# A change to a kernel

A Trainium2 kernel in raw Bass. Each change is traced through the code before it is run; then its result is given, and at the end why.

## The inputs

From the reference program:

~~~python
D_MODEL = 2048
BATCH = 1
SEQ = 256
DEPTH = 1
ATT_HEADS = 16
ATT_KV_HEADS = 2
HEAD_DIM = 64
ATT_WIDTH = ATT_HEADS * HEAD_DIM
KV_WIDTH = ATT_KV_HEADS * HEAD_DIM
GROUP = ATT_HEADS // ATT_KV_HEADS
WINDOW = 128
BLOCK = 128
ROT_DIM = HEAD_DIM // 4
ROPE_THETA = 500000.0
HG_HEADS = 8
HG_EXPAND = 128
HG_HEAD_V = 128
HG_F_WIDTH = HG_HEADS * HG_EXPAND
HG_V_WIDTH = HG_HEADS * HG_HEAD_V
CHUNK = 64
N_LB = DEPTH + 1
FFN_HIDDEN = ((8 * D_MODEL // 3 + 255) // 256) * 256
N_MOD = 6
IN_COLS = ATT_WIDTH + 2 * KV_WIDTH + 2 * HG_F_WIDTH + 2 * HG_V_WIDTH + 2 * D_MODEL
EPS = 1e-6
MIX_WIDTH = D_MODEL
HEAD_DIM_2 = 128
ATTN_WIDTH = MIX_WIDTH // 2
ATTN_HEADS = ATTN_WIDTH // HEAD_DIM_2
POOL_WIDTH = MIX_WIDTH - ATTN_WIDTH
POOL_WINDOWS = (2, 4, 8, 16)
POOL_GROUPS = len(POOL_WINDOWS)
POOL_GROUP_WIDTH = POOL_WIDTH // POOL_GROUPS
IN_WIDTH = 3 * ATTN_WIDTH + POOL_WIDTH
MOBA_BLOCK = 256
MOBA_TOPK = 3
Q_CHUNK = 64
REL_BUCKETS = 32
REL_MAX_DIST = 1024
NEG = -1e30
def setup_inputs(seed=0):
    out = dict(first_inputs(seed))
    for name, value in second_inputs(seed + 1).items():
        if name != "x":
            out[name + "_2"] = value
    return out
def setup_inputs(seed=0):
    import zlib
    import numpy as np
    out = dict(_drawn_inputs(seed))
    spreads = {}
    factors = {'attn_sinks': 2.972,
     'hg_lower_bounds': 3.87,
     'hg_norm': 3.149,
     'attn_norm_g_2': 5.415,
     'q_norm_g_2': 8.0,
     'k_norm_g_2': 8.0,
     'ffn_norm_g_2': 4.986,
     'conv_b_2': 8.0}
    for name, (base, spread) in spreads.items():
        noise = np.random.default_rng([zlib.crc32(name.encode()), seed]).standard_normal(out[name].shape)
        drawn = base * np.exp(spread * noise) if base else spread * noise
        out[name] = __import__('jax').numpy.asarray(drawn.astype(out[name].dtype))
    for name, factor in factors.items():
        out[name] = (out[name] * factor).astype(out[name].dtype)
    return out
~~~

## The kernel

This version passes the check below. Parts that the changes do not touch are left out, as marked.

~~~python
import math
import numpy as np
import concourse.bass as bass
from concourse import mybir
from contextlib import ExitStack
F32 = mybir.dt.float32
R32 = mybir.dt.float32r
BF16 = mybir.dt.bfloat16
I32 = mybir.dt.int32
ALU = mybir.AluOpType
ACT = mybir.ActivationFunctionType
AX = mybir.AxisListType
# ... lines 13 to 31 left out
KC = 4
# ... lines 33 to 118 left out
def two_block_kernel(nc, xT, params, cons, level_in, count_in, hot_in, rel_bias, pos, w_ada, w_in, w_attn, w_hgrn, w_out,
                     w_ffn_in, w_ffn_out, w_in2, pool_w, w_out2, w_up, w_down, out, stop_after=None):
    ctx = ExitStack()
    with ctx:
# ... lines 123 to 154 left out
        X = place("X", [P, DT, 2 * S], R32)
# ... lines 156 to 158 left out
        REG = (cursor[0] + 63) // 64 * 64 + 96
        KB = 1024
# ... lines 161 to 212 left out
        sq = place("sq", [P, DT, S], at=REG + 48 * KB)
# ... lines 214 to 259 left out
        sq_ready, ss_ready, rs_ready, nrm_full, nrm_hi, nrm_out = [sem(n) for n in
            ("sq_ready", "ss_ready", "rs_ready", "nrm_full", "nrm_hi", "nrm_out")]
# ... lines 262 to 264 left out
        pair_acc, quarter_acc = sem("pair_acc"), sem("quarter_acc")
# ... lines 266 to 268 left out
        SH = {n: sem("hg_" + n) for n in ("act", "prep", "ln", "cp", "d", "exp", "pr", "ma", "o", "oo", "sq", "ss", "rs", "full", "hi", "lo", "lbm", "lbe", "s", "vx", "m", "mo", "lr", "g1", "g2", "k", "cum", "pq", "rk", "nm")}
        S2 = {n: sem("a2_" + n) for n in ("sq", "ss", "rs", "qk", "vt", "vo", "row", "rowo", "dr", "hk", "s", "mx", "e",
# ... lines 271 to 276 left out
        def wide(W, k0, kt, c0, step=0):
            return (W.rearrange("(k p) n -> p k n", p=P), k0, kt, c0, step)
# ... lines 279 to 283 left out
        jobs = [
            Job("qkv", 1, [wide(w_in, 4 * q, 4, c0) for q in range(4) for c0 in (KA * P, 0, CW, 2 * CW, 3 * CW)]),
# ... lines 286 to 296 left out
            Job("in2q", 2, [wide(w_in2, 0, DT, 0, 2 * CW), wide(w_in2, 0, DT, CW, 2 * CW)], by_k=True),
# ... lines 298 to 320 left out
        J = {j.name: j for j in jobs}
# ... lines 322 to 374 left out
        def w_src(j, i, q):
            g, c = j.where[q]
            W, k0, kt, c0, step = j.groups[g]
            c = j.korder[c] if j.korder else c
            return W[:, k0 + c * KC:k0 + (c + 1) * KC, ds(c0 + i * step, CW)]
# ... lines 380 to 416 left out
        def pooled(eng, step, g, pads):
# ... lines 418 to 423 left out
            for _ in range(g + 1):
                step(eng.tensor_tensor(dst[:, :, 2 * width - 1:], src[:, :, 2 * width - 1:],
                                       src[:, :, width - 1:PW - width], ALU.add))
# ... lines 427 to 438 left out
        def _(sp):
# ... lines 440 to 460 left out
            def load_slow(j, i, kk):
                n, slots = SLOW[j.name][0], slow_w[j.name]
                k, s = DT * n + 4 * i + kk, kk % len(slots)
                if is_first(i) and kk == 0:
                    sp.wait_ge(ada_mm, j.m0 + j.iters * j.blocks)
                    sp.wait_ge(gate_used, J["hg"].a0 + J["hg"].iters * len(J["hg"].ada))
                if kk >= len(slots) or not is_first(i):
# ... lines 468 to 471 left out
                sp.dma_start(slots[s][:, :], ada_v[:, ds(4 * i + kk, 1), c0:c0 + GATE_CB].rearrange("p k n -> p (k n)")
# ... lines 473 to 516 left out
        def _(pool):
# ... lines 518 to 523 left out
            if runs("in2q"):
# ... lines 525 to 546 left out
        def _(act):
# ... lines 548 to 569 left out
            def job(j, after=None, side=None, funcs=None, peel=False):
                if funcs:
                    act.preload_act_table(funcs)
                def turn(j, i, final):
                    for p in range(j.n):
                        nxt = ahead(j, i, p, final)
                        if nxt and not split_late(j, p, final):
                            high(j, i, p)
                        if side:
                            side(i, p, final)
                        if p in j.ends and j.next is None and final and p == j.n - 1:
                            for t in range(2):
                                act.wait_ge(pe_chunk, chunks_done(j, i, j.ends[p]) + t)
                                nc.scalar.activation(half[:, bank_of(j, j.ends[p]) // 2, t, :],
                                                     psg[:, bank_of(j, j.ends[p]) + t, CW:2 * CW], ACT.Copy
                                                     ).then_inc(half_ready, 1)
                        elif p in j.ends:
                            g = j.ends[p]
                            take_half(j, i, g)
                            if after:
                                after(i, g)
                all_turns(act, j, turn, peel)
            nrm = [0]
            def norm_stats(src, sqb, extra=None, qs=range(4)):
                k = nrm[0]
                for q in qs:
                    if extra:
                        extra(q)
                    nc.scalar.activation(sqb[:, 4 * q:4 * q + 4, :], src[:, 4 * q:4 * q + 4, :], ACT.Square
                                         ).then_inc(sq_ready, 1)
# ... lines 600 to 603 left out
            def early_squares(sqb, stored):
                def after(i, g):
                    if i == 1 and g in (0, 2):
                        stored(i, g)
                        for q in ((0, 1) if g == 0 else (2,)):
                            nc.scalar.activation(sqb[:, 4 * q:4 * q + 4, :], y[:, 4 * q:4 * q + 4, :], ACT.Square
                                                 ).then_inc(sq_ready, 1)
# ... lines 611 to 628 left out
            def rows_out(b):
                act.wait_ge(stage_used, 4 * b + 4)
                if b:
                    act.wait_ge(ada_mm, b)
                nc.scalar.activation(rows[:, :], pss[:, 2 + b % 2, :], ACT.Copy).then_inc(row_out, 1)
            def first_squares(q):
                nc.scalar.activation(sq1[:, 4 * q:4 * q + 4, :], x1[:, 4 * q:4 * q + 4, :], ACT.Square).then_inc(sq_ready, 1)
# ... lines 636 to 639 left out
            rows_out(0)
# ... lines 641 to 643 left out
            act.wait_ge(S1["trig"], 2)
            nc.scalar.activation(sink_[:, :], red[:, :], ACT.Sin).then_inc(S1["tab"], 1)
            nc.scalar.activation(cosk[:, :], turn_[:, :], ACT.Sin).then_inc(S1["tab"], 1)
            def first_operand(q):
                act.wait_ge(mod_ready, q + 1)
                for t in range(4 * q, 4 * q + 4):
                    ins = nc.scalar.activation(X[:, t, 0:S], x1[:, t, :], ACT.Identity, scale=coef[:, 0, t:t + 1],
                                               bias=mod[:, t:t + 1])
                ins.then_inc(nrm_hi, 1)
            rows_out(1)
            first_operand(0)
            split_first(0, 1, 2, 3)
            def load(p):
                act.wait_ge(raw_used, landing(jobs[0], 0, p) - RING + 1)
                nc.scalar.dma_start(raw[:, slot_of(jobs[0], p), :, :], w_src(*ahead(jobs[0], 0, p, True))
                                    ).then_inc(landed[slot_of(jobs[0], p)], 16)
            for p in range(3):
                load(p)
            if runs("qkv"):
# ... lines 663 to 677 stand in the diff
                        act.wait_ge(S1["vt"], 1)
                        for b in range(4):
                            g = pss[:, 3, 0:S].rearrange("p (a g d) -> p g a d", a=2, g=2)[:, b // 2]
                            ins = nc.scalar.activation(v4[:, b, :, :], g, ACT.Copy)
                        ins.then_inc(S1["vo"], 1)
                job(J["qkv"], after, side)
                act.wait_ge(S1["dup"], 2)
                for b in range(4):
                    g = b // 2
                    ins = nc.scalar.activation(kd4[:, b, :], pss[:, 1, g * S:(g + 1) * S], ACT.Copy)
                ins.then_inc(S1["dupo"], 1)
            def one(a):
                return a.rearrange("p a s -> p (a s)")
            def head_inputs(h):
                nc.scalar.activation(hg_l[:, :], one(proj[:, ds(4 * h + HF, 1), :]), ACT.Ln, bias=eps_col[:, 1:2]
                                     ).then_inc(SH["ln"], 1)
                nc.scalar.activation(hg_q[:, :], one(proj[:, ds(4 * h + HQ, 1), :]), ACT.Copy)
                nc.scalar.activation(hg_v[:, :], one(proj[:, ds(4 * h + HI, 1), :]), ACT.Copy).then_inc(SH["cp"], 1)
            def head_decay(h):
# ... lines 697 to 708 left out
            def head_side(h, p, begins, ends, turns_, o_turn=6):
# ... lines 710 to 726 left out
                if p == o_turn:
# ... lines 728 to 731 left out
                    nc.scalar.activation(o_sq[:, :], pss[:, 0, 0:S], ACT.Square).then_inc(SH["sq"], 1)
# ... lines 733 to 825 left out
            def swiglu_after(j, tb, sb, fb, k0):
                def after(i, g):
# ... lines 828 to 830 left out
                    else:
                        act.wait_ge(full_ready, k0 + i + 1)
# ... lines 833 to 835 left out
            def conv_after(j, k0):
                def after(i, g):
                    act.wait_ge(rows_unit, 2 * (k0 + i) + g + 1)
# ... lines 839 to 846 left out
                    if g == 0:
                        act.wait_ge(SC["acc"], 2 * (k0 + i) + 1)
                        nc.scalar.activation(csg[:, :, :], cacc[:, 0, :, :], ACT.Silu).then_inc(gate_ready, 1)
                    else:
                        act.wait_ge(full_ready, 30 + k0 + i + 1)
# ... lines 852 to 854 left out
            if runs("out"):
# ... lines 856 to 860 left out
                for n, (a, b) in enumerate(MIX_PARTS):
                    act.wait_ge(y_ready, n + 1)
                    nc.scalar.activation(sq[:, a:b, :], x_res[:, a:b, :], ACT.Square).then_inc(sq_ready, 1)
# ... lines 864 to 868 left out
                for t in range(DT):
                    act.wait_ge(nrm_full, t + 1)
                    nc.scalar.activation(X[:, t, 0:S], sq_mix[:, t, :], ACT.Identity, bias=mod[:, 3 * DT + t:3 * DT + t + 1]
# ... lines 872 to 876 left out
                act.preload_act_table_set("natural_log_exp_and_others")
                job(J["dn1b"], None, pair_squares(J["dn1b"], sq_ffn, lambda i, g: act.wait_ge(add_done, 4 * i + g + 1)))
                act.wait_ge(add_done, 8)
                pair_square(sq_ffn, y, 14)
                high(J["dn1b"], J["dn1b"].iters - 1, J["dn1b"].n - 1)
                row_rstd()
            def two_high(n):
                act.wait_ge(y_ready, 5 + n + 1)
                for t in range(2 * n, 2 * n + 2):
                    ins = nc.scalar.activation(X[:, t, 0:S], x_res[:, t, :], ACT.Copy, scale=P_("attn_norm_g_2", t, t + 1))
                ins.then_inc(nrm_hi, 1)
            def two_squares(q):
                act.wait_ge(y_ready, 5 + 2 * q + 2)
                nc.scalar.activation(sq[:, 4 * q:4 * q + 4, :], x_res[:, 4 * q:4 * q + 4, :], ACT.Square
                                     ).then_inc(sq_ready, 1)
            if runs("in2q"):
                for n in range(4):
                    two_high(n)
                def side(i, p, final):
# ... lines 896 to 902 stand in the diff
                    t8 = slice(8 * n, 8 * n + 8)
                    if p == 0:
                        act.wait_ge(S2["unit"], 2 * n + 2)
                        nc.scalar.activation(sq2[:, t8, :], proj2[:, t8, :], ACT.Square).then_inc(S2["sq"], 1)
                    if p == 3:
                        act.wait_ge(S2["ss"], n + 1)
                        link(nc.scalar.activation(flat3(sq2[:, t8, :]), flat3(pss[:, :, :]), ACT.Ln,
                                                  scale=1.0 / P, bias=eps_col[:, 0:1]))
                        nc.scalar.activation(sq2[:, t8, :], sq2[:, t8, :], ACT.Exp, scale=-0.5).then_inc(S2["rs"], 1)
                def exponentials(b):
                    act.wait_ge(S2["mx"], b + 1)
                    for hh in range(4):
                        nc.scalar.activation(probs2[:, hh, 0:P], pss[:, hh, 0:P], ACT.Exp, bias=negm2[:, 0, hh:hh + 1],
                                             accum_out=den2[:, 0, hh:hh + 1])
                        nc.scalar.activation(probs2[:, hh, P:3 * P], pss[:, hh, P:3 * P], ACT.Exp,
                                             bias=negm2[:, 1, hh:hh + 1], accum_out=den2[:, 1, hh:hh + 1]
                                             ).then_inc(S2["e"], 1)
                def turned_probs(b):
                    act.wait_ge(S2["pt"], b + 1)
# ... lines 922 to 966 left out
            if runs("out2"):
                def pair_high(t):
                    for a in range(2):
                        o = PAR["ffn_norm_g_2"][0] + a
                        ins = nc.scalar.activation(X[:, ds(t + a, 1), 0:S].rearrange("p a s -> p (a s)"),
# ... lines 972 to 999 left out
        def _(dve):
# ... lines 1001 to 1015 left out
            def take_sum(j, i, g, dst):
                b = bank_of(j, g)
                dve.wait_ge(half_ready, group_no(j, i, g) + 1)
                if j.name == "qkv" and g >= 5:
                    here(nc.vector.tensor_tensor(dst, dst, half[:, b // 2, :, :], ALU.add))
                    nc.vector.tensor_tensor(dst, psg[:, b:b + 2, 0:CW], dst, ALU.add).then_inc(ps_free, 1)
                    return
                nc.vector.tensor_tensor(dst, psg[:, b:b + 2, 0:CW], half[:, b // 2, :, :], ALU.add).then_inc(ps_free, 1)
            def last_tiles(j, g):
                b = bank_of(j, g)
                for t in range(2):
                    d = x_res[:, 14 + t, :]
                    dve.wait_ge(half_ready, group_no(j, j.iters - 1, g) + t + 1)
                    nc.vector.tensor_tensor(t_g[:, t, :], psg[:, b + t, 0:CW], half[:, b // 2, t, :], ALU.add
                                            ).then_inc(add_done, 1)
                    dve.wait_ge(add_done, 24 + 2 * t)
                    nc.vector.tensor_tensor(d, d, t_g[:, t, :], ALU.add).then_inc(add_done, 1)
            def gate_step(j, i, k):
                accs, slots = GATES[j.name]
                s, b, kk = k % j.ring, k // DT, k % DT
                ck, acc = P_("c", kk, kk + 1), accs[b]
                if kk >= 1:
# ... lines 1038 to 1041 left out
                if kk == 0:
                    ins = nc.vector.tensor_scalar(acc[:, :], slots[s][:, :], ck, None, ALU.mult)
                else:
                    ins = nc.vector.scalar_tensor_tensor(acc[:, :], slots[s][:, :], ck, acc[:, :], ALU.mult, ALU.add)
                ins.then_inc(gate_used, 1)
            def slow_step(j, i, kk):
                n = SLOW[j.name][0]
                k = DT * n + 4 * i + kk
                ck = par[:, ds(4 * i + kk + PAR["c"][0], 1)]
                slots = slow_w[j.name]
                s = kk % len(slots)
                dve.wait_ge(slow_in[j.name][s], 16 * (kk // len(slots) + 1) + i * (64 // len(slots)))
                if is_first(i) and kk == 0:
                    dve.wait_ge(ada_mm, j.m0 + j.iters * j.blocks)
                    ins = nc.vector.tensor_scalar(slow_acc[:, :], slots[s][:, :], ck, None, ALU.mult)
                else:
                    dve.wait_ge(slow_used, k)
                    ins = nc.vector.scalar_tensor_tensor(slow_acc[:, :], slots[s][:, :], ck, slow_acc[:, :], ALU.mult, ALU.add)
                ins.then_inc(slow_used, 1)
            def gate_result(m, b=0):
                dve.wait_ge(ada_mm, m + 1)
                nc.vector.tensor_tensor(mod[:, ds(m * 4, 4)], pss[:, 3, 504 - 8 * b:512 - 8 * b:2],
                                        par[:, ds(m * 4 + PAR["b_ada"][0], 4)], ALU.add).then_inc(ada_out, 1)
# ... lines 1065 to 1069 left out
            def job(j, dest, after=None, side=None, peel=False):
                def turn(j, i, final):
                    for p in range(j.n):
                        nxt = ahead(j, i, p, final)
                        if nxt and not split_late(j, p, final):
                            low(j, i, p)
                        if j.ada and p == (14 if j.name == "hg" else 3) and not is_first(i):
                            gate_result(j.m0 + j.blocks * i - 1)
                        if j.name in LATE and p == 3 and is_first(i):
                            gate_result(J[LATE[j.name]].m0 + J[LATE[j.name]].iters * J[LATE[j.name]].blocks - 1)
                        for b in range(j.blocks):
                            if sum_at(j, b) is not None and p == sum_at(j, b) + 1:
                                gate_result(j.m0 + j.blocks * i + b, j.name == "hg")
                        for k, a in enumerate(j.ada):
                            if a == p:
                                gate_step(j, i, k)
                        if j.slow and p in SLOW[j.name][1]:
                            slow_step(j, i, SLOW[j.name][1].index(p))
                        if p == 3 and is_first(i) and j.prev is not None and j.prev.slow:
                            gate_result(j.prev.m0 + j.prev.iters * j.prev.blocks)
                        early = j.name == "m1" and is_first(i) and p == 9
                        if early:
                            take_sum(j, i, j.ends[p], dest(i, j.ends[p]))
                        if side:
                            side(i, p, final)
                        if p in j.ends and j.next is None and final and p == j.n - 1:
                            last_tiles(j, j.ends[p])
                        elif p in j.ends:
                            g = j.ends[p]
                            if not early:
                                take_sum(j, i, g, dest(i, g))
                            if after:
                                after(i, g)
                all_turns(dve, j, turn, peel or bool(j.ada or j.slow or (j.prev is not None and j.prev.slow)))
                if j.name == "out":
                    gate_result(j.m0 + j.iters * j.blocks - 1)
# ... lines 1106 to 1121 left out
            def first_result(b):
                t0 = 4 * FIRST_BLOCKS[b]
                dve.wait_ge(ada_mm, b + 1)
                nc.vector.tensor_tensor(mod[:, t0:t0 + 4], pss[:, 0, 8 * b:8 * b + 8:2], P_("b_ada", t0, t0 + 4), ALU.add
                                        ).then_inc(ada_out, 1)
                dve.wait_ge(ada_out, b + 1)
            def first_scale(q):
                first_result(2 * q)
                t0 = 4 * q
                here(nc.vector.scalar_tensor_tensor(coef[:, 0, t0:t0 + 4], mod[:, DT + t0:DT + t0 + 4], 1.0,
                                                    P_("g_pre_mix", t0, t0 + 4), ALU.add, ALU.mult))
            def first_shift(q):
                first_result(2 * q + 1)
                dve.sem_inc(mod_ready, 1)
            def first_full(q):
                for t in range(4 * q, 4 * q + 4):
                    ins = nc.vector.tensor_scalar(sq1[:, t, :], x1[:, t, :], coef[:, 0, t:t + 1], mod[:, t:t + 1], ALU.mult, ALU.add)
                here(ins)
            def first_low(q):
                t = slice(4 * q, 4 * q + 4)
                dve.wait_ge(nrm_hi, q + 1)
                nc.vector.tensor_tensor(X[:, t, S:2 * S], sq1[:, t, :], X[:, t, 0:S].bitcast(F32), ALU.subtract
                                        ).then_inc(nrm_out, 1)
            def first_quarter(q):
                first_shift(q)
                first_full(q)
                first_low(q)
# ... lines 1149 to 1157 left out
            here(nc.vector.tensor_scalar(turn_[:, :], ang[:, :], 1.0 / (2 * math.pi), 12582912.0, ALU.mult, ALU.add))
# ... lines 1159 to 1162 left out
            for cc in (c1, c2, c3):
                here(nc.vector.scalar_tensor_tensor(ang[:, :], turn_[:, :], -cc, ang[:, :], ALU.mult, ALU.add))
# ... lines 1165 to 1167 left out
            nc.vector.tensor_scalar(turn_[:, :], turn_[:, :], math.pi / 2, None, ALU.add).then_inc(S1["trig"], 1)
            M = lambda k: mod[:, k * DT:(k + 1) * DT]
            def unit_x():
                dve.wait_ge(rs_ready, 1)
                for q in range(4):
                    t = slice(4 * q, 4 * q + 4)
                    here(nc.vector.tensor_tensor(x1[:, t, :], x1[:, t, :], mid(rstd[:, :], 4), ALU.mult))
            def bounds():
                dve.wait_ge(SH["lbe"], 1)
                here(nc.vector.tensor_tensor(lbc[:, 3, :], lbc[:, 1, :], lbc[:, 2, :], ALU.add))
                here(nc.vector.reciprocal(lbc[:, 3, :], lbc[:, 3, :]))
                here(nc.vector.tensor_tensor(lbc[:, 4, :], lbc[:, 1, :], lbc[:, 3, :], ALU.mult))
                here(nc.vector.tensor_scalar(lbc[:, 5, :], lbc[:, 4, :], -1.0, 1.0, ALU.mult, ALU.add))
                dve.wait_ge(S1["tab"], 2)
                here(nc.vector.tensor_scalar(cosq[:, :], cosk[:, :], HD1 ** -0.5, None, ALU.mult))
                here(nc.vector.tensor_scalar(sinq[:, :], sink_[:, :], HD1 ** -0.5, None, ALU.mult))
            first_scale(0)
            unit_x()
            first_quarter(0)
            split_first(0, 1, 2, 3)
            rsn[0] += 1
# ... lines 1189 to 1197 stand in the diff
                        bounds()
                    if p == 18:
                        here(nc.vector.tensor_tensor(kr[:, :], proj[:, KA, :], cosk[:, :], ALU.mult))
                        dve.wait_ge(S1["swap"], 1)
                        here(nc.vector.tensor_tensor(ang[:, :], pss[:, 0, 0:S], sink_[:, :], ALU.mult))
                        nc.vector.tensor_tensor(kr[:, :], kr[:, :], ang[:, :], ALU.add).then_inc(S1["kr"], 1)
                job(J["qkv"], lambda i, g: proj[:, KA:KA + 2, :] if g % 5 == 0 else proj[:, 2 * (g % 5) - 2:2 * (g % 5), :], after, side)
                first_result(8)
            cum = decay[:, 6, :]
            def head_begin(h):
                dve.wait_ge(SH["ln"], h + 1)
                nc.vector.tensor_scalar(hg_k[:, :], proj[:, ds(4 * h + HF, 1), :].rearrange("p a s -> p (a s)"), -1.0, 1.0,
                                        ALU.mult, ALU.add).then_inc(SH["k"], 1)
                nc.vector.tensor_tensor_scan(cum, C_("chunk_scan"), hg_l[:, :], 0.0, ALU.mult, ALU.add).then_inc(SH["cum"], 1)
                dve.wait_ge(SH["cum"], h + 1)
                for n, m in enumerate(LEVELS):
                    b4 = cum.rearrange("p (n t m) -> p n t m", t=2, m=m)
                    d4 = decay[:, n, :].rearrange("p (n t m) -> p n t m", t=2, m=m)
                    ref = b4[:, :, 0, m - 1:m].broadcast_to((P, S // (2 * m), m))
# ... lines 1217 to 1235 left out
            def head_scores(h):
# ... lines 1237 to 1241 left out
                nc.vector.tensor_reduce(s_in[:, :, :], masked[:, :, :, :].rearrange("p l a t -> p a t l"), AX.X, ALU.add
# ... lines 1243 to 1266 left out
            if runs("hg"):
                SN = 7
                sn = [0]
                def side(b, p, final):
# ... lines 1271 to 1279 left out
                    if p == 1:
# ... lines 1281 to 1285 left out
                        nc.vector.tensor_tensor(qr[:, :, :], q_cos[:, :, :], q_sin[:, :, :], ALU.add).then_inc(S1["qr"], 1)
                    if p == 5:
                        dve.wait_ge(S1["s"], b + 1)
                        nc.vector.tensor_reduce(mx[:, 0, :], pss[:, :, 0:P], AX.X, ALU.max)
                        step(nc.vector.tensor_reduce(mx[:, 1, :], pss[:, :, P:3 * P], AX.X, ALU.max))
                        step(nc.vector.tensor_tensor(mx1[:, :, :], mx[:, :, :], mid(sk, 2), ALU.max))
                        step(nc.vector.tensor_scalar(negm[:, :, :], mx1[:, :, :], -1.0, None, ALU.mult))
                        nc.vector.tensor_tensor(es[:, :, :], negm[:, :, :], mid(sk, 2), ALU.add).then_inc(S1["mx"], 1)
                    if p == 8:
                        dve.wait_ge(S1["es"], b + 1)
                        step(nc.vector.tensor_tensor(den[:, :, :], den[:, :, :], es[:, :, :], ALU.add))
# ... lines 1297 to 1305 left out
                def after(i, g):
                    if g == 2:
                        dve.wait_ge(SH["act"], 3 * i + 2)
                        for a in range(2):
                            t = proj[:, ds(8 * i + HF + 4 * a, 1), :]
                            ins = nc.vector.tensor_scalar(t, t, lbc[:, 5, ds(2 * i + a, 1)], lbc[:, 4, ds(2 * i + a, 1)],
                                                          ALU.mult, ALU.add)
# ... lines 1313 to 1337 left out
            if runs("wh"):
                dve.wait_ge(gate_ready, 16)
                def after(i, g):
# ... lines 1341 to 1344 left out
                    nc.vector.tensor_tensor(full[:, :, :], u_h[:, :, :], proj[:, ds(2 * n, 2), :], ALU.add).then_inc(full_ready, 1)
# ... lines 1346 to 1349 left out
            def residual(dst, coefs, k, first):
                rsn[0] += 1
                dve.wait_ge(rs_ready, rsn[0])
                for q in range(4):
                    t = slice(4 * q, 4 * q + 4)
                    here(nc.vector.tensor_tensor(y[:, t, :], y[:, t, :], mid(rstd[:, :], 4), ALU.mult))
                    for a in range(4):
                        n = 4 * q + a
                        ins = nc.vector.scalar_tensor_tensor(x_res[:, n, :], y[:, n, :], coefs[:, n:n + 1], x_res[:, n, :],
                                                             ALU.mult, ALU.add)
# ... lines 1360 to 1367 left out
            def pair_added(j, sqb, k):
# ... lines 1369 to 1371 left out
                nc.vector.tensor_tensor(sqb[:, 0:2, :], sqb[:, 0:2, :], sqb[:, 2 * k:2 * k + 2, :], ALU.add).then_inc(pair_acc, 1)
# ... lines 1373 to 1386 left out
            def add_scaled(q):
                t = slice(4 * q, 4 * q + 4)
                here(nc.vector.tensor_tensor(y[:, t, :], y[:, t, :], mid(rstd[:, :], 4), ALU.mult))
                nc.vector.tensor_tensor(x_res[:, t, :], x_res[:, t, :], y[:, t, :], ALU.add).then_inc(y_ready, 1)
            def to_y(step, per):
                return lambda i, g: y[:, ds(step * i + 2 * g, 2), :]
            if runs("out"):
# ... lines 1394 to 1397 left out
                here(nc.vector.scalar_tensor_tensor(coef[:, 1, :], M(4), 1.0, P_("g_pre_ffn"), ALU.add, ALU.mult))
# ... lines 1399 to 1404 left out
                for a, b in MIX_PARTS:
                    here(nc.vector.tensor_tensor(y[:, a:b, :], y[:, a:b, :], mid(rstd[:, :], b - a), ALU.mult))
                    nc.vector.tensor_tensor(x_res[:, a:b, :], x_res[:, a:b, :], y[:, a:b, :], ALU.add).then_inc(y_ready, 1)
# ... lines 1408 to 1418 left out
                def unit_low(t):
                    dve.wait_ge(nrm_hi, 4 + t + 1)
                    dve.wait_ge(nrm_full, t + 1)
                    nc.vector.scalar_tensor_tensor(X[:, t, S:2 * S], sq_mix[:, t, :], M(3)[:, t:t + 1],
                                                   X[:, t, 0:S].bitcast(F32), ALU.add, ALU.subtract).then_inc(nrm_out, 1)
# ... lines 1424 to 1429 left out
            def swiglu(j, k0, g0):
                def after(i, g):
                    if g == 1:
# ... lines 1433 to 1435 left out
                        dve.wait_ge(fhi_ready, k0 + i + 1)
# ... lines 1437 to 1439 left out
            def add_y(j, dst):
                def after(i, g):
                    dve.wait_ge(ps_free, sums_done(j, i, g))
                    d = dst[:, ds(2 * (len(j.groups) * i + g), 2), :]
                    nc.vector.tensor_tensor(d, d, t_g[:, :, :], ALU.add).then_inc(add_done, 1)
                    dve.wait_ge(add_done, addn[j.name] + i * len(j.groups) + g + 1)
                return after
            addn = {"dn1b": 0, "out2": 8, "dn2b": 16}
            if runs("up1a"):
                job(J["up1a"], lambda i, g: (t_g, t_u)[g][:, :, :], swiglu(J["up1a"], 8, 16))
                job(J["dn1a"], to_y(8, 4))
                job(J["up1b"], lambda i, g: (t_g, t_u)[g][:, :, :], swiglu(J["up1b"], 20, 28), None, True)
                dve.wait_ge(ada_out, J["dn1a"].m0 + 4)
                here(nc.vector.tensor_tensor(coef[:, 3, :], M(5), P_("g_post_ffn"), ALU.mult))
                job(J["dn1b"], lambda i, g: t_g[:, :, :], add_y(J["dn1b"], y), pairs_scaled(J["dn1b"], sq_ffn, coef[:, 3, :]))
                pair_scaled(PAIRS["dn1b"] + 8, 14, coef[:, 3, :])
                low(J["dn1b"], J["dn1b"].iters - 1, J["dn1b"].n - 1)
                rsn[0] += 1
                dve.wait_ge(rs_ready, rsn[0])
                dve.wait_ge(local, ln[0])
            def two_add(n):
                t = slice(2 * n, 2 * n + 2)
                here(nc.vector.tensor_tensor(y[:, t, :], y[:, t, :], mid(rstd[:, :], 2), ALU.mult))
                nc.vector.tensor_tensor(x_res[:, t, :], x_res[:, t, :], y[:, t, :], ALU.add).then_inc(y_ready, 1)
# ... lines 1464 to 1472 stand in the diff
                    if g == 1:
                        dve.wait_ge(rs_ready, rsn[0])
                        dve.wait_ge(ps_free, sums_done(j, i, g))
                        t4 = proj2[:, 4 * i + t0:4 * i + t0 + 4, :]
                        nc.vector.tensor_tensor(t4, t4, mid(rstd[:, :], 4), ALU.mult).then_inc(S2["unit"], 1)
                return after
            if runs("in2q"):
                two_add(0)
                two_add(1)
                two_low(0)
                two_add(2)
                two_low(1)
                two_add(3)
                two_low(2)
                two_add(4)
                two_low(3)
                rsn[0] += 1
                def side(i, p, final):
                    if i == 0 and p < 4:
# ... lines 1492 to 1503 stand in the diff
                    dve.wait_ge(S2["unit"], 2 * n + 2)
                    t8 = proj2[:, 8 * n:8 * n + 8, :]
                    gain = P_("k_norm_g_2") if n else den2[:, 0, 0:1]
                    nc.vector.scalar_tensor_tensor(flat3(t8), flat3(t8), gain, flat3(sq2[:, 8 * n:8 * n + 8, :]),
                                                   ALU.mult, ALU.mult).then_inc(S2["qk"], 1)
                def maxima(b):
                    dve.wait_ge(S2["s"], b + 1)
                    nc.vector.tensor_reduce(mx2[:, 0, :], pss[:, :, 0:P], AX.X, ALU.max)
                    here(nc.vector.tensor_reduce(mx2[:, 1, :], pss[:, :, P:3 * P], AX.X, ALU.max))
                    nc.vector.tensor_scalar(negm2[:, :, :], mx2[:, :, :], -1.0, None, ALU.mult).then_inc(S2["mx"], 1)
                def shares(b):
                    dve.wait_ge(S2["e"], 4 * b + 4)
                    here(nc.vector.reciprocal(den2[:, :, :], den2[:, :, :]))
                    nc.vector.tensor_tensor(probs2[:, :, 0:P], probs2[:, :, 0:P], last(den2[:, 0, :], P), ALU.mult)
                    nc.vector.tensor_tensor(probs2[:, :, P:3 * P], probs2[:, :, P:3 * P], last(den2[:, 1, :], 2 * P),
                                            ALU.mult).then_inc(S2["pn"], 1)
                def side(i, p, final):
                    if i == 0 and p == 1:
# ... lines 1522 to 1568 left out
            if runs("out2"):
                def pair_low(n, t):
                    dve.wait_ge(pair_hi, n)
                    for a in range(2):
                        o = PAR["ffn_norm_g_2"][0] + a
                        xt = X[:, ds(t + a, 1), :].rearrange("p a s -> p (a s)")
# ... lines 1575 to 1577 left out
                def pair_added_at(i, a):
                    dve.wait_ge(pair_sq, PAIRS["out2"] + 2 * i + a)
                    dve.wait_ge(pair_acc, ACCS["out2"] + 2 * i + a - 2)
                    nc.vector.tensor_tensor(sq_up[:, 0:2, :], sq_up[:, 0:2, :], sq_up[:, ds(4 * i - 2 + 2 * a, 2), :], ALU.add
# ... lines 1582 to 1595 left out
            def conv(j, k0, f0, g0):
                def after(i, g):
                    t0 = (24 if j.name == "up2b" else 0) + (HIDT if g else 0)
                    n = 4 * (k0 + i) + 2 * g
# ... lines 1600 to 1602 left out
                    for tap_ in (1, 0):
                        for a in range(2):
# ... lines 1605 to 1607 left out
                            ins = nc.vector.scalar_tensor_tensor(cacc[:, g, a, :], cu[:, g, a, tap_:tap_ + CW],
                                                                 par[:, ds(2 * i + o, 1)], cacc[:, g, a, :],
                                                                 ALU.mult, ALU.add)
                            if a == 1 and tap_ == 1:
                                ins.then_inc(cmid, 1)
                                dve.wait_ge(cmid, 2 * (k0 + i) + g + 1)
                    ins.then_inc(SC["acc"], 1)
                    if g == 1:
                        dve.wait_ge(gate_ready, g0 + i + 1)
                        dve.wait_ge(SC["acc"], 2 * (k0 + i) + 2)
# ... lines 1618 to 1622 left out
            if runs("up2a"):
# ... lines 1624 to 1628 left out
                def side(i, p, final):
                    if i == 0 and p < 4:
                        t = slice(4 * p, 4 * p + 4)
                        here(nc.vector.tensor_tensor(x_res[:, t, :], x_res[:, t, :], y[:, t, :], ALU.add))
                job(J["dn2b"], lambda i, g: t_g[:, :, :], add_y(J["dn2b"], x_res), side)
        @block.tensor
        def _(pe):
# ... lines 1636 to 1648 left out
            def job(j, xs, ready=None, side=None, tile=lambda kk: kk, ready_k=None, k0=lambda g: 0):
                def turn(i):
                    for p in range(j.n):
# ... lines 1652 to 1655 left out
                        if ready and is_first(i):
                            ready(g, c)
                        pe.wait_ge(raw_used, landing_of(j, i, p) + 1)
                        by_tile = j.next is None and not is_first(i) and p == j.n - 1
                        for k, t in ([(k, t) for t in range(2) for k in range(KC)] if by_tile else
                                     [(k, t) for k in range(KC) for t in range(2)]):
                                kk = c * KC + k
                                if ready_k and is_first(i) and t == 0:
                                    ready_k(g, kk)
                                at = k0(g) + tile((j.korder[c] if j.korder else c) * KC + k)
# ... lines 1666 to 1668 left out
                                if kk < kt - 1:
                                    mm(o, hi, x[:, at, :], kk == 0, False)
# ... lines 1671 to 1701 left out
            def keep_warm(n):
                for _ in range(n):
                    nc.tensor.matmul(pss[:, 1, 0:3 * P], ident_bf[:, :], band_bf[:, :], start=True, stop=True,
                                     skip_group_check=True)
# ... lines 1706 to 1722 left out
            def quarters_sum(sqb):
                pe.wait_ge(quarter_acc, 3)
# ... lines 1725 to 1729 left out
            def norm_sum(sqb, qs=range(4)):
                pe.wait_ge(ones_set, 1)
                for q in qs:
                    pe.wait_ge(sq_ready, 4 * sqn[0] + q + 1)
# ... lines 1734 to 1741 left out
            def x_ready():
                k = nop[0]
                nop[0] += 1
                def ready(g, c):
                    if g == 0 and c < 4:
                        pe.wait_ge(nrm_out, 4 * k + c + 1)
                return ready
            def first_rows(b, *groups):
                for t in groups:
                    if t == 0 and b >= 2:
                        pe.wait_ge(row_out, b - 1)
                    for n in (8 * b + 2 * t, 8 * b + 2 * t + 1):
                        pe.wait_ge(staged[n % STAGES], 16 * (n // STAGES + 1))
                    for a in range(4):
                        n = 8 * b + 2 * t + a // 2
                        ins = mm(pss[32 * a:32 * a + 32, 2 + b % 2, :], c_rows[:, 4 * t + a, :],
                                 stage[n % STAGES][:, a % 2, :], t == 0, t == 3)
                    ins.then_inc(stage_used, 1)
            def first_sum(b):
                pe.wait_ge(row_out, b + 1)
                if b >= 1:
                    pe.wait_ge(ada_out, b)
                else:
                    pe.wait_ge(rs_ready, 1)
                for t in range(4):
                    o = 8 * b + 2 * t
                    ins = mm(pss[:, 0, o:o + 2], rows[:, t * P:(t + 1) * P], ones[:, 0:2])
                ins.then_inc(ada_mm, 1)
            pe.wait_ge(c_set, 1)
            pe.wait_ge(ones_set, 2)
            first_rows(0, 0, 1, 2)
            norm_sum(sq1, (0,))
            first_rows(0, 3)
            norm_sum(sq1, (1, 2, 3))
            first_rows(1, 0)
            first_sum(0)
            first_rows(1, 1, 2, 3)
            first_rows(2, 0)
            first_sum(1)
            first_rows(2, 1, 2)
            pe.sem_inc(S1["pv"], 1)
            pe.wait_ge(con_in, 16)
            pe.wait_ge(ones_set, 3)
            keep_warm(10)
            if runs("qkv"):
                def ready(g, c):
                    if g % 5 == 0:
                        pe.wait_ge(nrm_out, g // 5 + 1)
                def side(i, p):
                    b = 2 * (p // 5) + 2
                    if p < 15 and p % 5 == 0:
                        first_rows(b, 3)
                    if p < 15 and p % 5 == 1:
                        first_rows(b + 1, 0)
# ... lines 1796 to 1809 stand in the diff
                        mm(pss[:, 0, 0:S], C_("rope_swap"), proj[:, KA, :]).then_inc(S1["swap"], 1)
                        for a in range(2):
                            ins = nc.tensor.transpose(pss[:, 3, a * P:(a + 1) * P], proj[:, VA, a * P:(a + 1) * P], C_("ident"))
                        ins.then_inc(S1["vt"], 1)
                    if p == 19:
                        pe.wait_ge(S1["kr"], 1)
# ... lines 1816 to 1822 stand in the diff
                        if is_first(b):
                            pe.wait_ge(S1["dupo"], 1)
                            pe.wait_ge(S1["vo"], 1)
                        mm(pss[:, 1, :], C_("rope_swap"), proj[:, ds(2 * b, 2), :].rearrange("p a s -> p (a s)")
                           ).then_inc(S1["qswap"], 1)
                    if p == 4:
                        pe.wait_ge(ada_out, 2 * b + J["hg"].m0 - 1)
                        pe.wait_ge(S1["lo"], b + 1)
                        pe.wait_ge(S1["qr"], b + 1)
                        pe.wait_ge(S1["kv_now"], b + 1)
                        for hh in range(4):
                            nc.tensor.matmul(pss[:, hh, 0:3 * P], ident_bf[:, :], band_bf[:, :], start=True, stop=False,
                                             skip_group_check=True)
                        for pair in range(2):
                            for a, (lo_, hi_) in enumerate(((0, P), (P, 3 * P))):
                                for hh in (2 * pair, 2 * pair + 1):
                                    rows = slice(HD1 * (hh % 2), HD1 * (hh % 2) + HD1)
                                    ins = nc.tensor.matmul(pss[:, hh, lo_:hi_], qr[rows, pair, a * P:(a + 1) * P],
                                                           kd_now[rows, 0:hi_ - lo_], start=False, stop=True,
# ... lines 1842 to 1861 left out
                job(J["hg"], lambda g: X, None, side)
            def head_side(h, p, late, ss_turn=7):
# ... lines 1864 to 1887 left out
                if p == ss_turn:
                    pe.wait_ge(SH["sq"], h + 1)
                    pe.wait_ge(ada_out, J["hg"].m0 + 8 + late)
                    mm(pss[:, 3, 0:S], ones[:, :], o_sq[:, :]).then_inc(SH["ss"], 1)
            if runs("m1"):
# ... lines 1893 to 1896 left out
                job(J["m1"], lambda g: attn_x if g % 2 else X, None, side)
            if runs("gh"):
                job(J["gh"], lambda g: X, None, lambda i, p: head_side(i + 4, p, 1, 6 if is_static(i) and i == J["gh"].iters - 1 else 7))
            if runs("wh"):
                def ready(g, c):
                    if g == 0:
                        pe.wait_ge(SH["lo"], 4 * c + 4)
                job(J["wh"], lambda g: hgrn_x, ready)
            def operand_ready(k0):
                def ready(g, c):
                    if g == 0:
                        pe.wait_ge(opnd_ready, k0 + 2 * c + 2)
                return ready
            if runs("out"):
                job(J["out"], lambda g: merged, operand_ready(0))
                pairs_sum("out", sq_mix)
                keep_warm(18)
                pe.wait_ge(rs_ready, nrm[0])
                for n, (a, b) in enumerate(MIX_PARTS):
                    pe.wait_ge(sq_ready, 4 + n + 1)
                    for t in range(a, b):
                        ins = mm(pss[:, 0, 0:S], ones[:, :], sq[:, t, :], t == 0, t == DT - 1)
                ins.then_inc(ss_ready, 1)
                nrm[0] += 1
                keep_warm(10)
            if runs("up1a"):
                def x_tile(g, kk):
                    if g == 0:
                        pe.wait_ge(nrm_out, 4 + kk + 1)
                job(J["up1a"], lambda g: X, None, None, ready_k=x_tile)
                job(J["dn1a"], lambda g: hid, operand_ready(8))
                job(J["up1b"], lambda g: X)
                job(J["dn1b"], lambda g: hid, operand_ready(20))
                pairs_sum("dn1b", sq_ffn)
# ... lines 1931 to 1937 stand in the diff
                    if g == 0 and kk % 2 == 0:
                        pe.wait_ge(nrm_out, 20 + kk // 2 + 1)
                job(J["in2q"], lambda g: X, None, side, ready_k=x_pair)
                def head_sums(n):
                    pe.wait_ge(S2["sq"], n + 1)
                    for a in range(4):
                        t = 8 * n + 2 * a
                        ins = mm(pss[:, a, :], ones[:, :], sq2[:, t:t + 2, :].rearrange("p a s -> p (a s)"))
                    ins.then_inc(S2["ss"], 1)
                def scores(b):
                    for hh in range(4):
                        h = 4 * b + hh
                        for a, (lo_, hi_) in enumerate(((0, P), (P, 3 * P))):
                            o = pss[:, hh, lo_:hi_]
                            mm(o, C_("flip"), hank[:, h, P * (1 - a):S], True, False)
                            ins = mm(o, proj2[:, Q2 + h, a * P:(a + 1) * P], proj2[:, K2 + h, 0:hi_ - lo_], False, True)
                    ins.then_inc(S2["s"], 1)
                def turned(b):
                    pe.wait_ge(S2["pn"], b + 1)
# ... lines 1957 to 1983 left out
                job(J["in2k"], lambda g: X, None, side)
# ... lines 1985 to 1994 left out
                job(J["in2v"], lambda g: X, None, side)
# ... lines 1996 to 2022 left out
                job(J["in2p"], lambda g: X, None, side)
            if runs("out2"):
                def ready(g, c):
# ... lines 2026 to 2035 left out
                job(J["out2"], lambda g: hid, ready, side, lambda kk: kk if kk < 8 else kk + 8)
            if runs("up2a"):
                def ready(g, c):
# ... lines 2039 to 2043 left out
                job(J["up2a"], lambda g: X, ready, side)
                job(J["dn2a"], lambda g: hid, operand_ready(30))
                job(J["up2b"], lambda g: X)
# ... lines 2047 to 2083 left out
~~~

## The check

Each version is built for the chip and then run in the instruction-level simulator with its race detector on. The run must end, and the outputs must be finite and agree with the reference within bounds. A version can fail by a data race, a semaphore race, a deadlock, NaN or inf, wrong values, a read of memory that it has not written, or a refusal by the build. The simulator fills memory that was never written with NaN and refuses most reads of bytes that still belong to an earlier tile.

## Change 1, to the kernel above

~~~diff
--- before.py
+++ after.py
@@ -663,15 +663,19 @@
                 def after(i, g):
                     if g + 4 < 20:
                         load(g + 4)
-                    if g in (4, 9, 14):
+                    if g in (4, 9):
                         first_operand(g // 5 + 1)
+                    if g == 13:
+                        rows_out(7)
                 def side(i, p, final):
                     if p == 0:
                         load(3)
                     if p < 15 and p % 5 == 0:
                         rows_out(2 * (p // 5) + 2)
-                    if p < 15 and p % 5 == 4:
+                    if p in (4, 9):
                         rows_out(2 * (p // 5) + 3)
+                    if p == 14:
+                        first_operand(3)
                     if p == 19:
                         rows_out(8)
                     if p == 18:
@@ -896,7 +900,7 @@
                     if p < 4 and is_first(i):
                         two_high(p + 4)
                         two_squares(p)
-                    if i == 1 and p == 0:
+                    if i == 1 and p == 1:
                         row_rstd()
                 job(J["in2q"], None, side)
                 def head_roots(n, p):
@@ -1189,9 +1193,14 @@
             nrm[0] += 1
             if runs("qkv"):
                 def after(i, g):
-                    if g in (4, 9, 14):
+                    if g in (4, 9):
                         first_quarter(g // 5 + 1)
+                    if g == 13:
+                        first_shift(3)
+                        first_full(3)
                 def side(i, p, final):
+                    if p == 14:
+                        first_low(3)
                     if p < 15 and p % 5 == 1:
                         first_scale(p // 5 + 1)
                     if p == 3:
@@ -1464,9 +1473,18 @@
             def two_low(n):
                 dve.wait_ge(nrm_hi, 20 + n + 1)
                 dve.wait_ge(y_ready, 5 + n + 1)
+            def quarters_added():
+                for q in (1, 2, 3):
+                    dve.wait_ge(sq_ready, 9 + q + 1)
+                    if q > 1:
+                        dve.wait_ge(quarter_acc, q - 1)
+                    nc.vector.tensor_tensor(sq[:, 0:4, :], sq[:, 0:4, :], sq[:, 4 * q:4 * q + 4, :], ALU.add
+                                            ).then_inc(quarter_acc, 1)
                 for t in range(2 * n, 2 * n + 2):
                     ins = nc.vector.scalar_tensor_tensor(X[:, t, S:2 * S], x_res[:, t, :], P_("attn_norm_g_2", t, t + 1),
                                                          X[:, t, 0:S].bitcast(F32), ALU.mult, ALU.subtract)
+                    if j.name == "in2q" and i == 0 and g == 1:
+                        quarters_added()
                 ins.then_inc(nrm_out, 1)
             def unit_rows(j, t0):
                 def after(i, g):
@@ -1492,12 +1510,6 @@
                         if p < 3:
                             two_add(p + 5)
                         two_low(p + 4)
-                    for q in ((1, 2) if p == 4 else (3,) if p == 5 else ()) if i == 0 else ():
-                        dve.wait_ge(sq_ready, 9 + q + 1)
-                        if q > 1:
-                            dve.wait_ge(quarter_acc, q - 1)
-                        nc.vector.tensor_tensor(sq[:, 0:4, :], sq[:, 0:4, :], sq[:, 4 * q:4 * q + 4, :], ALU.add
-                                                ).then_inc(quarter_acc, 1)
                 job(J["in2q"], lambda i, g: proj2[:, 4 * i + 2 * g:4 * i + 2 * g + 2, :], unit_rows(J["in2q"], Q2), side)
                 def unit_heads(n):
                     dve.wait_ge(S2["rs"], n + 1)
@@ -1796,14 +1808,16 @@
                         first_sum(b)
                     if p < 15 and p % 5 in (2, 3):
                         first_rows(b + 1, p % 5 - 1)
-                    if p < 15 and p % 5 == 4:
+                    if p == 13:
+                        first_rows(7, 3)
+                    if p in (4, 9):
                         first_rows(b + 1, 3)
-                        if p < 14:
-                            first_rows(b + 2, 0)
+                        first_rows(b + 2, 0)
                         first_sum(b + 1)
-                        if p < 14:
-                            first_rows(b + 2, 1, 2)
-                        keep_warm(10 if p < 14 else 24)
+                        first_rows(b + 2, 1, 2)
+                        keep_warm(10)
+                    if p == 14:
+                        keep_warm(18)
                     if p in (15, 16, 17, 18):
                         first_rows(8, p - 15)
                     if p == 17:
@@ -1816,7 +1830,10 @@
                         for g in range(2):
                             mm(pss[:, 1, g * S:(g + 1) * S], C_("kv_pick", g * P, (g + 1) * P), kr[:, :]).then_inc(S1["dup"], 1)
                         first_sum(8)
-                job(J["qkv"], lambda g: X, ready, side, k0=lambda g: 4 * (g // 5))
+                def sum_within(g, kk):
+                    if g == 14 and kk == 2:
+                        first_sum(7)
+                job(J["qkv"], lambda g: X, ready, side, ready_k=sum_within, k0=lambda g: 4 * (g // 5))
             if runs("hg"):
                 def side(b, p):
                     if p == 0:
@@ -1931,7 +1948,7 @@
                 keep_warm(18)
             if runs("in2q"):
                 def side(i, p):
-                    if i == 1 and p == 0:
+                    if i == 1 and p == 1:
                         pe.wait_ge(rs_ready, nrm[0])
                         quarters_sum(sq)
                 def x_pair(g, kk):
~~~

### Trace

1. The hunks, in order.
 - ACT, qkv `after`/`side`: `first_operand(3)` moves from after group 14 to side turn 14, and `rows_out(7)` from side turn 14 to after group 13. Touches `X`, `rows`, PSUM bank `pss` 3, `row_out`, `nrm_hi`.
 - ACT, in2q side: `row_rstd()` moves from `p == 0` to `p == 1` of iteration 1.
 - DVE, qkv: `first_quarter(3)` is split into `first_shift(3)` and `first_full(3)` after group 13, and `first_low(3)` at side turn 14. Touches `mod`, `sq1`, `X`, `ada_out`, `mod_ready`, `nrm_out`.
 - DVE, near `two_low`: a new `def quarters_added():` is inserted after the two waits of `two_low`, and an `if` calling `quarters_added()` is inserted in the `for t` loop. Touches `sq`, `quarter_acc`, `X`, `nrm_out`.
 - DVE, in2q side: the inline loop adding the quarters of `sq` is removed.
 - PE, qkv side: `first_rows(7, 3)` goes to p 13, `first_sum(7)` leaves p 14, and the `keep_warm` counts change (bank `pss` 1).
 - PE, qkv job: `sum_within` calls `first_sum(7)` at group 14, kk 2.
 - PE, in2q side: `quarters_sum(sq)` moves to `p == 1`.

2. The row chain for block 7. At p 12 and 13, b = 2*(13//5)+2 = 6, so `first_rows(b + 1, p % 5 - 1)` gives `first_rows(7, 1)` and `first_rows(7, 2)`; the new line adds `first_rows(7, 3)` at p 13. `first_rows(7, 0)` comes at p 11 from `p % 5 == 1`. The four groups 0 to 3 are issued once each, in order, and `stage_used` reaches 4*7+4 = 32, the value `rows_out(7)` waits for. At p 4, b = 2 gives blocks 3 and 4; at p 9, b = 4 gives 5 and 6, as before. The counts close.

3. Does `first_sum(7)` in mid-group cause a cycle? It waits `row_out` 8 and `ada_out` 7. `rows_out(7)` is issued by ACT after group 13, and waits only `stage_used` 32 and `ada_mm` 7. The `first_sum(b)` printed in the side runs with b = 6 earlier, at p 11, where `p % 5 == 1`. None of these waits needs group 14 to finish. DVE then takes `first_result(7)` on `ada_mm` 8 after group 13, having already freed that group with `take_sum`. The printed lines show no cycle here.

4. Does `first_sum(7)` disturb the open group 14? It writes `pss[:, 0, 56:64]`, while the group accumulates in `psg`; a different tensor with its own banks. The Trainium skill's PSUM page says a first matmul clears the `has_written` bits only of the bank its output lies in, on the quadrants written. `sum_within` fires at kk 2 and `t == 0` only, so once. Group 14 has kt = 4, so kk 2 exists. This closes.

5. Quarter 3 of the operand. `first_scale(3)` is at p 11, since 11 % 5 == 1, and it writes `coef` columns 12 to 15. `first_shift(3)` raises `mod_ready` to 4 after the `ada_out` wait. ACT's `first_operand(3)` at side 14 waits `mod_ready` 4 and raises `nrm_hi` to 4. DVE's `first_low(3)` waits `nrm_hi` 4 and raises `nrm_out` to 4, and PE reads that quarter first at g 15, behind `pe.wait_ge(nrm_out, g // 5 + 1)` = 4. `first_low` reads `sq1`, which `first_full` ended with `here`. The order holds.

6. The buffer `rows` and bank 2: `rows_out(8)` comes at side 19 with `ada_mm` 8, which `first_sum(7)` supplies, so the overwrite of `rows` follows its reader. `first_rows(8, 0)` at p 15 waits `row_out` 7, and block 6, the previous user of bank 2, was copied by `rows_out(6)`. `keep_warm(18)` writes bank 1 with the same operands as before. This closes too.

7. The DVE hunk at `two_low`. After the edit the text reads:
 `def two_low(n):` with `dve.wait_ge(nrm_hi, 20 + n + 1)` and `dve.wait_ge(y_ready, 5 + n + 1)`, then `def quarters_added():` at the same indentation as `def two_low`. The second `def` ends the first function's body. So what remains of `two_low`? Two waits only. The lines `for t in range(2 * n, 2 * n + 2):`, the `scalar_tensor_tensor` into `X[:, t, S:2 * S]` and `ins.then_inc(nrm_out, 1)` are indented as the body of `quarters_added`.

8. Is `quarters_added` ever called? The only printed call is `quarters_added()` under `if j.name == "in2q" and i == 0 and g == 1:`, which sits inside that same function's `for t` loop. `unit_rows`, whose `after(i, g)` has those names j, i and g, is shown in the next context lines without a call. The removed loop in the in2q side left none either. The function is defined and never entered, so its free names n, j, i, g raise nothing at definition.

9. What waits are left without an increment? Count `nrm_out`: quarters 0 to 3 give 4, then `unit_low(t)` for 16 tiles gives 20, matching the constant in `pe.wait_ge(nrm_out, 4 + kk + 1)`, whose last value is 20. In in2q, `x_pair(0, 0)` waits `nrm_out` for 20 + 0 + 1 = 21. Its producer was `two_low(0)`. Now `two_low(0)` to `two_low(7)` increment nothing.

10. Can DVE raise `nrm_out` later? Its in2q `take_sum` waits `half_ready` for group 0, which ACT raises after PE finishes that group. PE stands at the first operand of that group, on 21. ACT waits for PE's chunk and DVE waits for ACT, so no engine raises `nrm_out`. That is a standstill on every schedule.

11. A second missing producer: `quarters_sum` does `pe.wait_ge(quarter_acc, 3)`, and the only `then_inc(quarter_acc, 1)` printed is in the uncalled function. PE would stop there at i 1, p 1 if it passed step 9. The low half of `X` would also be stale in in2q, but PE does not get so far.

12. The moved `row_rstd()` and `quarters_sum(sq)` both go to i 1, p 1, so they match each other, and change nothing about the standstill.

13. Weighing: the qkv rearrangement closes in the printed lines. The certain fault is the split of `two_low`: PE's wait for `nrm_out` 21 at the start of in2q is never met, then `quarter_acc` 3. No race seen earlier comes before it. The forecast is a deadlock.

Verdict before the run: it deadlocks (chance of passing: 2 in 100).

### Result

The version deadlocked.

~~~text
DeadlockException: Deadlock detected!
simulate(): machine quiescent with 44 timeline(s) still parked — deadlock:
  core 0 I-15865: parked on SemWait { wait: SyncWait { sync_type: semaphore, id: 155, ant_name: Some("nrm_out"), wait_mode: sem_ge_imm, wait_value: Some(21), wait_reg: None }, receive_overhead_ns: 29 }
  core 0 I-2001:
~~~

## Trying a fix

Steps 7 to 9 found this fault: PE's `x_pair` parks on `nrm_out` 21, which the emptied `two_low` never raises; the message is cut after that. A repair can restore its body and call `quarters_added` in `unit_rows`, before its `rs_ready` wait, curing step 11 too.

~~~diff
--- before.py
+++ after.py
@@ -1474,4 +1474,8 @@
                 dve.wait_ge(nrm_hi, 20 + n + 1)
                 dve.wait_ge(y_ready, 5 + n + 1)
+                for t in range(2 * n, 2 * n + 2):
+                    ins = nc.vector.scalar_tensor_tensor(X[:, t, S:2 * S], x_res[:, t, :], P_("attn_norm_g_2", t, t + 1),
+                                                         X[:, t, 0:S].bitcast(F32), ALU.mult, ALU.subtract)
+                ins.then_inc(nrm_out, 1)
             def quarters_added():
                 for q in (1, 2, 3):
@@ -1481,12 +1485,8 @@
                     nc.vector.tensor_tensor(sq[:, 0:4, :], sq[:, 0:4, :], sq[:, 4 * q:4 * q + 4, :], ALU.add
                                             ).then_inc(quarter_acc, 1)
-                for t in range(2 * n, 2 * n + 2):
-                    ins = nc.vector.scalar_tensor_tensor(X[:, t, S:2 * S], x_res[:, t, :], P_("attn_norm_g_2", t, t + 1),
-                                                         X[:, t, 0:S].bitcast(F32), ALU.mult, ALU.subtract)
+            def unit_rows(j, t0):
+                def after(i, g):
                     if j.name == "in2q" and i == 0 and g == 1:
                         quarters_added()
-                ins.then_inc(nrm_out, 1)
-            def unit_rows(j, t0):
-                def after(i, g):
                     if g == 1:
                         dve.wait_ge(rs_ready, rsn[0])
~~~

`two_low(0)` raises `nrm_out` to 21 again, and the three additions raise `quarter_acc` to 3 before DVE waits for `rs_ready`. The risk is the move to `p == 1`: DVE waits for that root before its next turn, so if PE's side call follows the chunk and weights are split only one chunk ahead, a second standstill appears. The left-out lines decide this; a pass is somewhat likelier. Chance of passing: 66 in 100.

The patched version passed the check.

The run confirms that `two_low` raises `nrm_out` again and that the moved sum closes in the simulator; the patched version was not run on a chip. The patch cures the fault and gives up no part of the change. The standstill that the forecast feared at `p == 1` did not come. Whether PE's side call precedes the chunk, or how far ahead weights are split, was a guess at left-out lines and stays open.

## Why change 1 failed

The deciding rule comes from the code: a wait needs an increment that can still be issued, and Python gives an indented line to the nearest less-indented `def` above it, if no line at that `def`'s indentation or less stands between them. Before the change the loop and its increment stood in `two_low`, and the sums of the quarters stood inline in the in2q side, so both were issued. A chip would be harmed too: the Trainium skill's page on debugging hangs names an unsatisfiable semaphore wait as a cause of a hang (not run).

The trace in hindsight. The forecast was right, by the real cause: steps 7 to 10 decided it, and the reported value 21 confirms step 9's count.

Step 11's second fault, the missing `quarter_acc` increments, is absent from the patched version, which calls `quarters_added()` at i 0, g 1. Step 10 rested on the unprinted body of ACT's `take_half`, while DVE's `take_sum` is printed with its wait on `half_ready`. That the parked wait is at 21 shows that PE got past the qkv rearrangement without stopping, and the patched version passed with the same qkv lines.

Step 12 matched the two moves to `p == 1` with each other, but did not weigh DVE's `rs_ready` wait after group 1 of iteration 0, which depends on both. The passing run shows that they hold together.

To carry over. When a change inserts a new `def` among existing lines, read which function now owns the lines below it, and for each increment moved that way check that its new owner is called, and at a place that can be reached while the waits that need it are still unmet.
